# A change to a kernel

A Trainium2 kernel in Tile. Each change is traced through the code before it is run; then its result is given, and at the end why.

## The reference

~~~python
import jax, jax.numpy as jnp
from jax import lax
import numpy as np
D_MODEL = 1024
BATCH = 1
SEQ = 1024
DEPTH = 2
DEC_BATCH = 1
DEC_SEQ = 32
PAST_LEN = 256
CHUNK = 64
N_MIXERS = 2
N_SGU_LAYERS = (DEPTH + 1) // 2
N_POOL_LAYERS = DEPTH // 2
D_SGU = 2 * D_MODEL
SGU_GROUPS = 8
SGU_GROUP_DIM = D_SGU // SGU_GROUPS
SGU_LEN = 128
POOL_WINDOWS = (2, 4, 8, 16)
POOL_GROUPS = len(POOL_WINDOWS)
POOL_GROUP_DIM = D_MODEL // POOL_GROUPS
POOL_MAX_W = max(POOL_WINDOWS)
POOL_STATE = POOL_MAX_W - 1
D_FF = 4 * D_MODEL
N_MOD = 6
EPS = 1e-6
kernel_name = "hybrid_sgu_pool_stream_encoder_step"
def rmsnorm(x, g):
    xf = x.astype(jnp.float32)
    y = xf * lax.rsqrt(jnp.mean(xf * xf, axis=-1, keepdims=True) + EPS)
    return (y * g.astype(jnp.float32)).astype(x.dtype)
def sgu_chunk_mask():
    pos = jnp.arange(SGU_LEN)
    return (pos[None, :] // CHUNK) <= (pos[:, None] // CHUNK)
def sgu_mixer(h, w_in, g_v, w_s, b_s, w_out, T):
    bsz, L, _ = h.shape
    z = jax.nn.gelu(h @ w_in)
    u, v = jnp.split(z, 2, axis=-1)
    v = rmsnorm(v, g_v)
    vr = v.reshape(bsz, L // T, T, SGU_GROUPS, SGU_GROUP_DIM)
    w = w_s[:, :T, :T] * sgu_chunk_mask()[:T, :T].astype(w_s.dtype)
    s = jnp.einsum('gij,bnjgd->bnigd', w, vr)
    s = s + jnp.transpose(b_s[:, :T])[None, None, :, :, None]
    s = s.reshape(bsz, L, D_SGU)
    return (u * s) @ w_out, v
def pool_mixer(h_ext, n_out, w_grp, scale):
    bsz, L, _ = h_ext.shape
    hf = h_ext.astype(jnp.float32)
    csum = jnp.pad(jnp.cumsum(hf, axis=1), ((0, 0), (POOL_MAX_W, 0), (0, 0)))
    rows = jnp.arange(L - n_out, L)
    start = POOL_MAX_W + L - n_out
    outs = []
    for g, w in enumerate(POOL_WINDOWS):
        sl = slice(g * POOL_GROUP_DIM, (g + 1) * POOL_GROUP_DIM)
        win = csum[:, start:start + n_out, sl] - csum[:, start - w:start - w + n_out, sl]
        cnt = jnp.minimum(w, rows + 1).astype(jnp.float32)[None, :, None]
        outs.append(win / cnt)
    pooled = jnp.concatenate(outs, axis=-1) - hf[:, L - n_out:]
    pooled = pooled.astype(h_ext.dtype).reshape(bsz, n_out, POOL_GROUPS, POOL_GROUP_DIM)
    y = jnp.einsum('btgc,gcd->btgd', pooled, w_grp).reshape(bsz, n_out, D_MODEL)
    return y * scale
def trunk(x, c, pool_cache, g_norm, w_ada, b_ada, sgu_w_in, sgu_g_v, sgu_w_s, sgu_b_s,
          sgu_w_out, pool_w_grp, pool_scale, ffn_w_up, ffn_w_down):
    sample = pool_cache is not None
    L = x.shape[1]
    sgu_states, pool_states = [], []
    for i in range(DEPTH):
        mod = jax.nn.silu(c) @ w_ada[i] + b_ada[i]
        sh1, sc1, gt1, sh2, sc2, gt2 = jnp.split(mod[:, None, :], N_MOD, axis=-1)
        h = rmsnorm(x, g_norm[i, 0]) * (1 + sc1) + sh1
        j = i // N_MIXERS
        if i % N_MIXERS == 0:
            T = L if sample else SGU_LEN
            mix, v = sgu_mixer(h, sgu_w_in[j], sgu_g_v[j], sgu_w_s[j], sgu_b_s[j], sgu_w_out[j], T)
            if sample:
                sgu_states.append(v)
        else:
            h_ext = jnp.concatenate([pool_cache[j].astype(h.dtype), h], axis=1) if sample else h
            mix = pool_mixer(h_ext, L, pool_w_grp[j], pool_scale[j])
            pool_states.append(h_ext[:, h_ext.shape[1] - POOL_STATE:])
        x = x + gt1 * rmsnorm(mix, g_norm[i, 1])
        h = rmsnorm(x, g_norm[i, 2]) * (1 + sc2) + sh2
        f = jnp.square(jax.nn.relu(h @ ffn_w_up[i])) @ ffn_w_down[i]
        x = x + gt2 * rmsnorm(f, g_norm[i, 3])
    return x, sgu_states, pool_states
def setup_inputs(seed: int = 0) -> dict:
    key = jax.random.key(seed)
    ks = jax.random.split(key, 20)
    f32 = jnp.float32
    nrm = lambda k, shape, s=1.0: (jax.random.normal(k, shape, f32) * s)
    return {
        "x_prompt": nrm(ks[0], (BATCH, SEQ, D_MODEL)),
        "x_sample": nrm(ks[1], (DEC_BATCH, DEC_SEQ, D_MODEL)),
        "cache_pool": nrm(ks[2], (N_POOL_LAYERS, DEC_BATCH, POOL_STATE, D_MODEL)),
        "c_prompt": nrm(ks[3], (BATCH, D_MODEL)),
        "c_sample": nrm(ks[4], (DEC_BATCH, D_MODEL)),
        "g_norm": 1.0 + nrm(ks[5], (DEPTH, 4, D_MODEL), 0.05),
        "w_ada": nrm(ks[6], (DEPTH, D_MODEL, N_MOD * D_MODEL), 0.5 * D_MODEL ** -0.5),
        "b_ada": nrm(ks[7], (DEPTH, N_MOD * D_MODEL), 0.02),
        "sgu_w_in": nrm(ks[8], (N_SGU_LAYERS, D_MODEL, 2 * D_SGU), D_MODEL ** -0.5),
        "sgu_g_v": 1.0 + nrm(ks[9], (N_SGU_LAYERS, D_SGU), 0.05),
        "sgu_w_s": nrm(ks[10], (N_SGU_LAYERS, SGU_GROUPS, SGU_LEN, SGU_LEN), SGU_LEN ** -0.5),
        "sgu_b_s": 1.0 + nrm(ks[11], (N_SGU_LAYERS, SGU_GROUPS, SGU_LEN), 0.1),
        "sgu_w_out": nrm(ks[12], (N_SGU_LAYERS, D_SGU, D_MODEL), D_SGU ** -0.5),
        "pool_w_grp": nrm(ks[13], (N_POOL_LAYERS, POOL_GROUPS, POOL_GROUP_DIM, POOL_GROUP_DIM), POOL_GROUP_DIM ** -0.5),
        "pool_scale": 1.0 + nrm(ks[14], (N_POOL_LAYERS, D_MODEL), 0.1),
        "ffn_w_up": nrm(ks[15], (DEPTH, D_MODEL, D_FF), D_MODEL ** -0.5),
        "ffn_w_down": nrm(ks[16], (DEPTH, D_FF, D_MODEL), D_FF ** -0.5),
    }
def reference(x_prompt, x_sample, cache_pool, c_prompt, c_sample, g_norm, w_ada, b_ada,
              sgu_w_in, sgu_g_v, sgu_w_s, sgu_b_s, sgu_w_out, pool_w_grp, pool_scale,
              ffn_w_up, ffn_w_down):
    y_prompt, _, pool_p = trunk(x_prompt, c_prompt, None, g_norm, w_ada, b_ada, sgu_w_in,
                                sgu_g_v, sgu_w_s, sgu_b_s, sgu_w_out, pool_w_grp, pool_scale,
                                ffn_w_up, ffn_w_down)
    y_sample, sgu_s, pool_s = trunk(x_sample, c_sample, cache_pool, g_norm, w_ada, b_ada, sgu_w_in,
                                    sgu_g_v, sgu_w_s, sgu_b_s, sgu_w_out, pool_w_grp, pool_scale,
                                    ffn_w_up, ffn_w_down)
    state_pool_prompt = jnp.stack(pool_p, axis=0)
    state_sgu_sample = jnp.stack(sgu_s, axis=0)
    state_pool_sample = jnp.stack(pool_s, axis=0)
    return (y_prompt, y_sample, state_pool_prompt, state_sgu_sample, state_pool_sample)
_drawn_inputs = setup_inputs
def setup_inputs(seed=0):
    import zlib
    import numpy as np
    out = dict(_drawn_inputs(seed))
    spreads = {}
    factors = {}
    for name, (base, spread) in spreads.items():
        noise = np.random.default_rng([zlib.crc32(name.encode()), seed]).standard_normal(out[name].shape)
        drawn = base * np.exp(spread * noise) if base else spread * noise
        out[name] = __import__('jax').numpy.asarray(drawn.astype(out[name].dtype))
    for name, factor in factors.items():
        out[name] = (out[name] * factor).astype(out[name].dtype)
    return out
~~~

## The kernel

This version passes the check below. Parts that the changes do not touch are left out, as marked.

~~~python
from collections import deque
from contextlib import ExitStack
import concourse.bass as bass
import concourse.tile as tile
from concourse import mybir
from concourse.masks import make_identity
from concourse._compat import with_exitstack
F32 = mybir.dt.float32
F32R = mybir.dt.float32r
AF = mybir.ActivationFunctionType
ALU = mybir.AluOpType
AX = mybir.AxisListType
P = 128
D = 1024
KB = D // P
SEQ = 1024
DEC = 32
SGU = 2048
FF = 4096
EPS = 1e-6
HALO = 16
NV = 2
TILES = [(0, 384, 0), (384, 384, 0), (768, 256, DEC)]
NT = len(TILES)
W_SLOTS = 16
RAW_SLOTS = 3
WINDOWS = (2, 4, 8, 16)
# ... lines 28 to 53 left out
):
    nc = tc.nc
    act = nc.scalar.activation
    mm = nc.tensor.matmul
    time = {"pe": 0.0, "dve": 0.0}
    def tick(us):
        time["pe"] += us
        time["dve"] = max(time["dve"], time["pe"] - 4.0)
    def on_dve(op, fixed, rate):
        def run(out, *args, **kw):
            n = 1
            for k in out.shape[1:]:
                n *= k
            time["dve"] += fixed + n / rate
            return op(out, *args, **kw)
        return run
    tt = on_dve(nc.vector.tensor_tensor, 0.16, 930.0)
    stt = on_dve(nc.vector.scalar_tensor_tensor, 0.16, 840.0)
    ts = on_dve(nc.vector.tensor_scalar, 0.1, 930.0)
    def pool(name, **kw):
        return ctx.enter_context(tc.tile_pool(name=name, bufs=1, reuse_waits="tile", **kw))
# ... lines 75 to 78 left out
    dram = pool("dram", space=bass.MemoryType.DRAM)
    ncol = [p + s for _, p, s in TILES]
    segs = [
        [(0, p, 0)] + ([(p, s, 1)] if s else []) for _, p, s in TILES
    ]
    hh = [None] * NT
    hl = [None] * NT
    rows = [
        [(g_norm.rearrange("l f (k p) -> (l f k) p", p=P), 64)],
        [(b_ada.rearrange("l (k p) -> (l k) p", p=P), 96)],
        [
            (c_prompt.rearrange("o (k p) -> (o k) p", p=P), 8),
            (c_sample.rearrange("o (k p) -> (o k) p", p=P), 8),
            (pool_scale.rearrange("o (k p) -> (o k) p", p=P), 8),
            (sgu_g_v.rearrange("o (k p) -> (o k) p", p=P), 16),
        ],
    ]
    vecs = [
        (const if i == 1 else small).tile([P, sum(k for _, k in parts)], F32, name=f"vec{i}")
        for i, parts in enumerate(rows)
    ]
    acc = [const.tile([P, KB, HALO + n], F32, name=f"acc{t}") for t, n in enumerate(ncol)]
    xd = [dram.tile([P, KB, n], F32, name=f"xd{t}") for t, n in enumerate(ncol)]
    vd = dram.tile([SEQ + DEC, SGU], F32, name="vd")
    LAST = [(0, 0, P), (P, 0, P), (ncol[-1] - P, P - DEC, DEC)]
    xsd = dram.tile([DEC, KB, P // DEC, ncol[-1]], F32, name="xsd")
    ident = const.tile([P, P], F32, name="ident")
    make_identity(nc, ident)
    onesr = const.tile([P, P], F32R, name="ones")
    one = work.tile([P, 384], F32, tag="c", bufs=3, name="one")
    nc.vector.memset(one[:, :P], 1.0)
    nc.vector.tensor_copy(onesr, one[:, :P])
    ones = onesr.bitcast(F32)
    squares = small.tile([P, DEC], F32, name="squares")
    nc.vector.tensor_tensor(
        out=squares, in0=ident[:, 0:DEC], in1=ident[:, DEC : 2 * DEC], op=ALU.add
    )
    for i in (2, 3):
        nc.vector.tensor_tensor(
            out=squares, in0=squares, in1=ident[:, i * DEC : (i + 1) * DEC], op=ALU.add
        )
    inv = small.tile([P, 16], F32, name="inv")
    epsT = small.tile([P, 1], F32, name="eps")
    nc.vector.memset(epsT, EPS * D / P)
    for i in range(16):
        nc.vector.memset(inv[:, i : i + 1], 1.0 / (i + 1))
    def A(t, kb, c0=0, w=None):
        w = ncol[t] - c0 if w is None else w
        return acc[t][:, kb, HALO + c0 : HALO + c0 + w]
    def room(part, t, name, dtype=F32):
        return work.tile([P, KB, ncol[t]], dtype, tag=f"h{part}{t}", bufs=1, name=name)
    def ps_up(name):
        return psum.tile([P, 512], F32, tag="pu", bufs=2, name=name)
    def ps_dn(name):
        return psum.tile([P, 512], F32, tag="pd", bufs=3, name=name)
    def ps_ms(name):
        return psum.tile([P, 512], F32, tag="pm", bufs=3, name=name)
    def t_m(name):
        return work.tile([P, 384], F32, tag="m", bufs=3, name=name)
    def t_c(name):
        return work.tile([P, 384], F32, tag="c", bufs=3, name=name)
    def t_st(name):
        return small.tile([P, 4], F32, tag="st", bufs=6, name=name)
    def t_x(name, shape):
        return small.tile(shape, F32, tag="x3", bufs=3, name=name)
    def t_raw(name):
        return work.tile([P, 1024], F32, tag="raw", bufs=RAW_SLOTS, name=name)
    vec_rows = [t_m(f"row{i}") for i in range(3)]
    def load_vectors(i, part):
        at = sum(k for _, k in rows[i][: part.start])
        for ap, k in rows[i][part]:
            nc.scalar.dma_start(vec_rows[i][at : at + k, :P], ap)
            at += k
    csil = small.tile([P, KB, NV], F32, name="csil")
    csil32 = work.tile([P, NV, 256], F32, tag="aa", bufs=2, name="csil32").rearrange(
        "p v (k m) -> p (v k) m", m=32
    )[:, 0:KB, :]
    def turn_conditions():
        raw = vec_rows[2]
        nc.vector.memset(csil32, 0.0)
        act(out=raw[0:16, P : 2 * P], in_=raw[0:16, :P], func=AF.Silu)
        act(out=raw[0:16, 2 * P : 2 * P + 1], in_=epsT[0:16, :], func=AF.Sqrt)
        pt = ps_ms("csilT")
        nc.tensor.transpose(pt[:, 0:16], raw[0:16, P : 2 * P], ident[0:16, 0:16])
        nc.vector.tensor_copy(csil, pt[:, 0:16].rearrange("p (v k) -> p k v", v=NV))
        nc.vector.tensor_copy(csil32[:, :, 0:NV], csil)
    def turn_vectors():
        for raw, v in zip(vec_rows, vecs):
            n = v.shape[1]
            pt = ps_ms("rowT")
            nc.tensor.transpose(pt[:, :n], raw[:n, :P], ident[:n, :n])
            nc.vector.tensor_copy(v, pt[:, :n])
    gT = vecs[0]
# ... lines 172 to 174 left out
    def g_of(l, f):
        return gT[:, (l * 4 + f) * 8 : (l * 4 + f) * 8 + 8]
    ssx = small.tile([P, 9], F32, name="ssx")
    nc.vector.memset(ssx, 1.0)
    shift = small.tile([P, 2, 2, KB, NV], F32, name="shift")
    coef = small.tile([P, 2, 4, NV, KB], F32, name="coef")
    stream = []
    witem = {}
    def add_w(key, ap, shape):
        stream.append(("w", key, ap, shape))
# ... lines 185 to 211 left out
    def add_x(b):
        if b < 8:
            ap = x_prompt[0, b * P : (b + 1) * P, :]
        else:
            ap = x_sample[0]
        stream.append(("x", b, ap, None))
    def v_item(p, q):
        return (
            ("v", p, q),
            sgu_w_in[0][q * 256 : (q + 1) * 256, SGU + p * 512 : SGU + (p + 1) * 512].rearrange(
                "(k p) f -> p k f", p=P
            ),
            (2, 512),
        )
    def w_vpiece(p):
        for q in range(4):
            add_w(*v_item(p, q))
    def w_groups(n):
        gs, _ = mixes[n]
# ... lines 231 to 248 left out
        l, c, _ = passes[n]
# ... lines 250 to 273 left out
    def some_ada(n):
        for _ in range(min(n, len(rest))):
            add, l, j = rest.pop(0)
            add(l, j)
# ... lines 278 to 316 left out
    def in_raw(k):
        kind, key = stream[k][:2]
        return kind != "x" and not (kind == "ada" and k < first_ada)
# ... lines 320 to 326 left out
    def issue():
        while state["issued"] < len(stream):
# ... lines 329 to 337 left out
            else:
                r = work.tile([P, 1024], F32, tag="W", bufs=W_SLOTS, name=f"raw{k}")
# ... lines 340 to 349 left out
    def do_w(key, r):
        wh = work.tile([P, 1024], F32R, tag="W", bufs=W_SLOTS, name="wh_" + "_".join(map(str, key)))
        wl = work.tile([P, 1024], F32R, tag="W", bufs=W_SLOTS, name="wl_" + "_".join(map(str, key)))
        act(out=wh, in_=r, func=AF.Copy)
        witem[key] = (wh, wl)
        if key == ("v", 0, 0):
            late_lo.append(lambda: tt(out=wl, in0=r, in1=wh.bitcast(F32), op=ALU.subtract))
        else:
            tt(out=wl, in0=r, in1=wh.bitcast(F32), op=ALU.subtract)
# ... lines 359 to 411 left out
        def fold():
            x = s[:, :256].rearrange("p (h a j) -> p a h j", h=2, a=4)
            pb = gather(f"adat{l}_{sl}", [x[:, a, :, 0:NV] for a in range(4)])
            ada_finish(
                l, sl // 4, 2 * (sl % 4), pb[:, : 2 * NV].rearrange("p (k v) -> p k v", v=NV)
            )
        pe_folds.append(fold)
    def do_ada(l, sl, q, r, w):
        nq = w // 128
        if q == 0:
            aas = [
                work.tile([P, 512], F32, tag="aa", bufs=2, name=f"aa{l}_{sl}_{w}_{i}")
# ... lines 424 to 441 left out
        if i == 0:
            ada_acc["sums"] = small.tile([P, NV, DEC], F32, tag="sums", bufs=2, name=f"sums{l}_{which}")
        sums = ada_acc["sums"]
# ... lines 445 to 447 left out
        nb = w // DEC
# ... lines 449 to 458 left out
        def fold():
            state["folds"] -= 1
            x = sums.rearrange("p v (k a) -> p a v k", a=4)
            pa = gather(f"ada{l}_{which}", [x[:, a] for a in range(4)])
            ada_finish(l, which, 0, pa[:, : NV * KB].rearrange("p (v k) -> p k v", v=NV))
        defer(fold, fold_lag[0])
    fold_lag = [3.0]
    def defer(step, us=None):
        at = 0.0 if us is None else max(time["pe"], time["dve"]) + us
        deferred.append((at, step))
    def run_deferred(force=False):
        n = len(deferred)
        while n > 0 and (force or deferred[0][0] <= time["pe"]):
            deferred.pop(0)[1]()
            n -= 1
    def x_squares(b, r):
        nr = P if b < 8 else DEC
        act(
            out=junk[:nr, :, :P],
            in_=r[:nr],
            func=AF.Square,
            accum_out=ssx[:nr, b : b + 1],
        )
    def x_turn(b, r):
        t = min(b // 3, 2)
        c0 = (b - 3 * t) * P
        nr = P if b < 8 else DEC
        for half in range(2):
# ... lines 487 to 499 left out
    def do_x(b, r):
        x_squares(b, r)
        if b < 3:
            x_turn(b, r)
        else:
            x_turns.append(lambda: x_turn(b, r))
    def stream_ready():
        k = state["next"]
        if k >= len(stream):
            return False
        if stream[k][0] == "w":
            i = wpos[stream[k][1]] - W_SLOTS // 2
            return i < 0 or worder[i] in wdone
        return True
# ... lines 514 to 534 left out
    def folds_hold(kind, key):
        if kind not in ("ada", "wide"):
            return False
        ns = 4 if kind == "ada" else 2
        return key[2] == 0 and key[1] % ns == 0 and state["folds"] > 1
    def stream_waits():
        kind, key = stream[state["next"]][:2]
        if kind == "w":
            return bool(fillers) and wpos[key] > state["used"] + 5 and time["dve"] > time["pe"] + 1.0
        if folds_hold(kind, key):
            return True
        return kind in ("ada", "wide") and time["dve"] > time["pe"] + 0.5
    def need_w(key):
        state["used"] = max(state["used"], wpos[key])
        while key not in witem:
            assert stream_ready(), key
            stream_step()
        return witem[key]
    def need_ada(l, which):
        k = max(ada_last[(l, which * 4 + i)] for i in range(4))
        while state["next"] <= k:
            assert stream_ready()
            stream_step()
        run_deferred(True)
        run_deferred(True)
    def w_finish(key):
        wdone.add(key)
# ... lines 562 to 565 left out
        def open_(f):
            return force or gates.get(f[0], 0.0) <= time["pe"]
# ... lines 568 to 586 left out
    def weave(streams=1):
        if streams:
            n = 0
            run_deferred()
            while n < streams and stream_ready() and not stream_waits():
                stream_step()
                n += 1
        while time["dve"] < time["pe"] and fillers:
            if not pull():
                break
    def finish(tag):
        while any(f[0] == tag for f in fillers):
            pull(True)
    def spread(t, ss, tag, out, dg):
        npr, nsm = TILES[t][1], TILES[t][2]
        blk = [(c * P, P) for c in range(npr // P)] + ([(npr, nsm)] if nsm else [])
        nb = len(blk)
        ms, r0, q = t_st(f"ms_{tag}"), t_st(f"r0_{tag}"), t_st(f"q_{tag}")
# ... lines 605 to 608 left out
        stt(out=q[:, :nb], in0=q[:, :nb], scalar=-0.5, in1=ms[:, :nb], op0=ALU.mult, op1=ALU.mult)
        stt(out=r0[:, :nb], in0=q[:, :nb], scalar=1.5, in1=r0[:, :nb], op0=ALU.add, op1=ALU.mult)
        yield False
        pb = ps_ms(f"pb_{tag}")
        for b, (c0, w) in enumerate(blk):
            act(out=dg[:w, c0 : c0 + w], in_=ident[:w, :w], func=AF.Copy, scale=r0[:w, b : b + 1])
        for b, (c0, w) in enumerate(blk):
# ... lines 616 to 618 left out
    class Stat:
        def __init__(self, t, tag, split=True):
            self.t, self.tag, self.n, self.split = t, tag, ncol[t], split
        def square(self, k, src=None):
# ... lines 623 to 650 left out
            if k + w == KB and self.split:
                self.parts = [
                    work.tile([P, 384], F32R, tag=g, bufs=3, name=f"s{g}_{self.tag}") for g in "cm"
# ... lines 654 to 664 left out
        def finish(self, out):
# ... lines 666 to 672 left out
            r = work.tile([P, 384], F32, tag="rr", bufs=2, name=f"r_{self.tag}")[:, :n]
# ... lines 674 to 679 left out
            yield False
    def residual(st, l, cf, tag, out, store=True, stat=True):
        t = st.t
        n = ncol[t]
        xos = {}
        def load(k2):
            xos[k2] = t_x(f"xo_{tag}_{k2}", [P, 2, n])
            nc.sync.dma_start(xos[k2], xd[t][:, 2 * k2 : 2 * k2 + 2, :])
# ... lines 688 to 691 left out
        for half in range(2):
# ... lines 693 to 714 left out
        out.append(st2)
    def modulate(st, l, cf, sh, keep=False):
        t = st.t
        got = []
        yield from st.finish(got)
        yield from apply(t, l, cf, sh, got[0])
    def apply(t, l, cf, sh, r, keep=False):
        hh[t] = room("h", t, f"hh{l}_{cf}_{t}", F32R)
        hl[t] = room("l", t, f"hl{l}_{cf}_{t}", F32R)
# ... lines 724 to 726 left out
        for part in parts:
# ... lines 728 to 753 left out
    def first_norm(t):
        n = ncol[t]
        nb = 3
        cp = t_c(f"r_h0_{t}")
        got = []
        yield from spread(t, ssx[:, 3 * t : 3 * t + nb], f"h0_{t}", got, cp)
        act(out=cp[:, :n], in_=got[0][:, :n], func=AF.Copy)
        yield "statistics"
        yield from apply(t, 0, 0, 0, cp, keep=True)
    def products(ps, n, terms):
        last = len(terms) - 1
        tick(3 * len(terms) * (0.004 + n / 2265.0))
        for i, (wh, wl, rh, rl) in enumerate(terms):
            mm(ps[:, :n], wh, rh, start=i == 0, stop=False)
            mm(ps[:, :n], wh, rl, start=False, stop=False)
            mm(ps[:, :n], wl, rh, start=False, stop=i == last)
    ssqv = small.tile([P, 9, 4], F32, name="ssqv")
# ... lines 771 to 793 left out
    def v_end(ps, p, b):
        m = P if b < 8 else DEC
        vt = t_x(f"vt{p}_{b}", [P, 512])
        z = ps
        if b == 8:
            act(out=vt[:m, :], in_=ps[m : 2 * m, :], func=AF.Copy)
            tt(out=vt[:m, :], in0=vt[:m, :], in1=ps[:m, :], op=ALU.add)
            z = vt
        act(out=vt[:m, :], in_=z[:m, :], func=AF.Gelu_apprx_tanh)
        act(out=ps[:m, :], in_=vt[:m, :], func=AF.Square, accum_out=ssqv[:m, b, p : p + 1])
        nc.sync.dma_start(vd[b * P : b * P + m, p * 512 : (p + 1) * 512], vt[:m, :])
    def statistics(h):
        while next(h) != "statistics":
            pass
    def stream_to(kind, key):
        k = max(i for i, s in enumerate(stream) if s[0] == kind and s[1] == key)
        while state["next"] <= k:
            stream_step()
        run_deferred()
# ... lines 813 to 832 left out
    def early_end(bs):
        for b in bs:
            v_end(early_ps[b], 0, b)
    def conditions(q):
        stream_to("ada", (0, 4 + q, 1))
        stream_to("ada", (0, q, 1))
        pe_folds.pop(0)()
# ... lines 840 to 882 left out
        ps = ps_ms("pv0_5")
# ... lines 884 to 894 left out
        for _ in h2:
            pass
    hs = []
    for half in range(2):
        x = work.tile([P, 384], F32R, tag="rr", bufs=2, name=f"hs{half}")[:, : 8 * DEC].rearrange(
# ... lines 900 to 905 left out
    rv = small.tile([P, 9], F32, name="rv")
    rms = small.tile([P, 9, 2], F32, name="rms")
    def v_rms(t):
        c = slice(3 * t, 3 * t + 3)
        x, m, q = rv[:, c], rms[:, c, 0], rms[:, c, 1]
        nc.vector.tensor_reduce(out=x, in_=ssqv[:, c, :], op=ALU.add, axis=AX.X)
        ts(m, x, 1.0 / SGU, EPS, op0=ALU.mult, op1=ALU.add)
        act(out=x, in_=m, func=AF.Sqrt)
        nc.vector.reciprocal(out=x, in_=x)
        tt(out=q, in0=x, in1=x, op=ALU.mult)
        stt(out=q, in0=q, scalar=-0.5, in1=m, op0=ALU.mult, op1=ALU.mult)
        stt(out=x, in0=q, scalar=1.5, in1=x, op0=ALU.add, op1=ALU.mult)
# ... lines 918 to 921 left out
        ps = ps_dn(f"pv{p}_{b}")
# ... lines 923 to 951 left out
    def flush():
        while pending:
            pending.pop(0)()
    def t_hid(kind, name):
        return work.tile([P, 384], F32R, tag="h" + kind, bufs=5, name=name)
    def split(dst_hi, dst_lo, src, n):
        act(out=dst_hi[:, :n], in_=src[:, :n], func=AF.Copy)
        tt(out=dst_lo[:, :n], in0=src[:, :n], in1=dst_hi[:, :n].bitcast(F32), op=ALU.subtract)
    def accumulate(t, d, ps, first):
        n = ncol[t]
        if first:
            act(out=A(t, d), in_=ps[:, :n], func=AF.Copy)
        else:
            tt(out=A(t, d), in0=A(t, d), in1=ps[:, :n], op=ALU.add)
    def up_terms(wkey, t):
        wh, wl = need_w(wkey)
        return [
            (wh[:, k * P : (k + 1) * P], wl[:, k * P : (k + 1) * P], hh[t][:, k, :], hl[t][:, k, :])
            for k in range(KB)
        ]
    sgu_stack = ExitStack()
    sgu = sgu_stack.enter_context(tc.tile_pool(name="sgu", bufs=1, reuse_waits="tile"))
    def sgu_group(g):
        wt = sgu.tile([P, P], F32, tag="wt", bufs=2, name=f"wt{g}")
        nc.sync.dma_start(wt, sgu_w_s[0, g])
        bb = sgu.tile([P, P], F32, tag="bs", bufs=2, name=f"bs{g}")
        nc.scalar.dma_start(bb, sgu_b_s[0, g].partition_broadcast(P))
        def turn():
            pt = ps_ms(f"wsT{g}")
            nc.tensor.transpose(pt[:, :P], wt, ident)
            nc.vector.tensor_copy(wt, pt[:, :P])
            nc.vector.memset(wt[64:P, 0:64], 0.0)
        return wt, bb, [turn]
    def sgu_item(p, t, mix, after):
        gs, tiles = mixes[p]
        last = t == tiles[-1]
        n = ncol[t]
        col0, npr, nsm = TILES[t]
# ... lines 990 to 992 left out
        def inputs(g):
            vl = vls[g] = t_x(f"vl{g}_{t}", [P, 3, 256])
            nc.sync.dma_start(
                vl[:, :nch, :],
                vd[col0 : col0 + npr, g * 256 : (g + 1) * 256].rearrange("(c p) d -> p c d", p=P),
            )
            if nsm:
                nc.gpsimd.memset(vl[:, nch, :], 0.0)
                nc.sync.dma_start(
                    vl[:nsm, nch, :], vd[SEQ : SEQ + nsm, g * 256 : (g + 1) * 256]
                )
        def factors(g):
            wt, _, turn = mix[g]
            while turn:
                turn.pop()()
            wr = wrs[g] = t_m(f"wr{g}_{t}")
            for c in range(nch):
                b = col0 // P + c
                ts(wr[:, c * P : (c + 1) * P], wt, rv[:, b : b + 1], None, op0=ALU.mult)
            if nsm:
                nc.vector.memset(wr[:, npr : npr + nsm], 0.0)
                ts(wr[:nsm, npr : npr + nsm], wt[:nsm, :nsm], rv[:nsm, 8:9], None, op0=ALU.mult)
        us = []
        def up(g, k):
            if k == 0:
                inputs(g)
            ps = ps_up(f"pu{g}_{t}_{k}")
            products(ps, n, up_terms(("u", p, g, k), t))
            if k == 0:
                factors(g)
            if last:
                w_finish(("u", p, g, k))
            u = t_m(f"u{g}_{t}_{k}")
            act(out=u[:, :n], in_=ps[:, :n], func=AF.Gelu_apprx_tanh)
            us.append(u)
        def gate(g):
# ... lines 1029 to 1050 left out
            for k, sp in enumerate(sps):
                f = 2 * g + k
                s = t_c(f"s{g}_{t}_{k}")
                stt(
                    out=s[:, :npr].rearrange("p (c j) -> p c j", j=P),
                    in0=sp[:, :npr].rearrange("p (c j) -> p c j", j=P),
                    scalar=gvT[:, f : f + 1],
                    in1=bb.unsqueeze(1).broadcast_to([P, nch, P]),
# ... lines 1059 to 1061 left out
                if nsm:
                    stt(
                        out=s[:, npr : npr + nsm],
                        in0=sp[:, npr : npr + nsm],
                        scalar=gvT[:, f : f + 1],
                        in1=bb[:, :nsm],
# ... lines 1068 to 1074 left out
        def down():
            for d in range(KB):
                ps = ps_dn(f"po{gs[0]}_{t}_{d}")
                terms = []
                for j, (a, b) in enumerate(hid):
                    wh, wl = need_w(("o", p, gs[j // 2], d // 4))
                    o = (j % 2) * 512 + (d % 4) * P
                    terms.append((wh[:, o : o + P], wl[:, o : o + P], a[:, :n], b[:, :n]))
                products(ps, n, terms)
                accumulate(t, d, ps, gs[0] == 0)
                if d == 0 and after is not None:
                    st = Stat(t, f"rs_{t}")
                if after is not None:
                    st.square(d)
                if last and d % 4 == 3:
                    for g in gs:
                        w_finish(("o", p, g, d // 4))
                weave(d % 2)
            if after is not None:
                after(st)
        for j in range(4):
            up(gs[j // 2], j % 2)
# ... lines 1097 to 1102 left out
    def ffn_item(p, t, after):
        l, c, tiles = passes[p]
        last = t == tiles[-1]
        n = ncol[t]
        hid = []
        def up(j):
            ps = ps_up(f"pf{l}_{c}_{t}_{j}")
            products(ps, n, up_terms(("up", p, j), t))
            if last:
                w_finish(("up", p, j))
            r = t_m(f"r{l}_{c}_{t}_{j}")
            act(out=r[:, :n], in_=ps[:, :n], func=AF.Relu)
            a, b = t_hid("h", f"fh{l}_{c}_{t}_{j}"), t_hid("l", f"fl{l}_{c}_{t}_{j}")
            act(out=r[:, :n], in_=r[:, :n], func=AF.Square)
            split(a, b, r, n)
            hid.append((a, b))
        def down():
            for d in range(KB):
                ps = ps_dn(f"pg{l}_{c}_{t}_{d}")
                wh, wl = need_w(("dn", p, d // 2))
                terms = []
                for j in range(4):
                    o = j * 256 + (d % 2) * P
                    a, b = hid[j]
                    terms.append((wh[:, o : o + P], wl[:, o : o + P], a[:, :n], b[:, :n]))
                products(ps, n, terms)
                accumulate(t, d, ps, c == 0)
                if d == 0 and after is not None:
                    st = Stat(t, f"rf{l}_{t}", l == 0 or t < NT - 1)
                if after is not None:
                    st.square(d)
                    if l == 1 and t == NT - 1:
                        scale_last(d)
                        if d in (2, 4, 6):
                            turn_last(d - 2)
                            turn_last(d - 1)
                if last and d % 2 == 1:
                    w_finish(("dn", p, d // 2))
                weave(d % 2)
            if after is not None:
                after(st)
        for j in range(4):
            up(j)
            weave()
            if j == 0:
                flush()
        pending.append(down)
    last_ps = {}
    def scale_last(d):
        t = NT - 1
        if d == 0:
            last_ps["x"], last_ps["raw"] = (
                room(part, 0, f"xlast_{part}").rearrange("p k n -> p (k n)").rearrange(
                    "p (b d) -> p b d", d=D
                )
                for part in "hl"
            )
            src = xsd.rearrange("c k q n -> c (k q) n")
            for i, (c0, r0, nr) in enumerate(LAST):
                for r1 in range(r0, r0 + nr, DEC):
                    nc.sync.dma_start(
                        last_ps["raw"][r1 : r1 + DEC, i, :].rearrange("p (m n) -> p m n", n=DEC),
                        src[:, :, c0 + r1 : c0 + r1 + DEC],
                    )
        if d in (3, 4, 5):
            i, r0, nr = d - 3, LAST[d - 3][1], LAST[d - 3][2]
            nc.vector.transpose(
                out=last_ps["x"][r0 : r0 + nr, i, :], in_=last_ps["raw"][r0 : r0 + nr, i, :]
            )
        for c0, w, v in segs[t]:
            a = A(t, d, c0, w)
            act(out=a, in_=a, func=AF.Copy, scale=coef[:, 1, 3, v, d : d + 1])
    def turn_last(d):
        half = d // 4
        for i, (c0, _, _) in enumerate(LAST):
            if d % 4 == 0:
                take = ps_up if half == 0 and i < 2 else (ps_ms if half == 0 or i < 2 else ps_dn)
                last_ps[(i, half)] = take(f"yT{i}_{half}")
            nc.tensor.transpose(
                last_ps[(i, half)][:, (d % 4) * P : (d % 4 + 1) * P], A(NT - 1, d, c0, P), ident
            )
    def mix_to_ffn(st, l):
        t = st.t
        out = []
        need_ada(l, 2)
        yield from residual(st, l, 1, f"r1_{l}_{t}", out)
        if l == 1 and t == NT - 1:
            for q in range(P // DEC):
                nc.sync.dma_start(xsd[:, :, q, :], acc[t][DEC * q : DEC * (q + 1), :, HALO:])
        need_ada(l, 4)
        yield from modulate(out[0], l, 2, 3)
    def to_ffn0(st):
        fillers.append((f"ffn0_{st.t}", mix_to_ffn(st, 0)))
    for p, (gs, tiles) in enumerate(mixes):
        mix = {g: sgu_group(g) for g in gs}
        for t in tiles:
            sgu_item(p, t, mix, to_ffn0 if gs[-1] == 7 else None)
    sgu_stack.close()
    late = pool("late")
    pool_ext = {}
    def to_pool(st):
        t = st.t
        n = ncol[t]
        npr, nsm = TILES[t][1], TILES[t][2]
        def run():
            need_ada(0, 5)
            out = []
            yield from residual(st, 0, 3, f"r2_0_{t}", out)
            need_ada(1, 1)
            got = []
            yield from out[0].finish(got)
            r = got[0]
            if nsm:
                ext = t_m("ext")
                pool_ext["e"] = ext.rearrange("p (k c) -> p k c", k=KB)
                for half in range(2):
                    cr = t_x(f"cache{half}", [P, 512])
                    nc.sync.dma_start(cr[:15, :], cache_pool[0, 0, :, half * 512 : (half + 1) * 512])
                    pt = ps_ms(f"cacheT{half}")
                    for i in range(4):
                        k = half * 4 + i
                        nc.tensor.transpose(
                            pt[:, i * 16 : i * 16 + 15], cr[:15, i * P : (i + 1) * P], ident[:15, :15]
                        )
                    nc.vector.tensor_copy(
                        pool_ext["e"][:, half * 4 : half * 4 + 4, 1:16],
                        pt[:, :64].rearrange("p (a b) -> p a b", a=4)[:, :, 0:15],
                    )
                nc.vector.memset(pool_ext["e"][:, :, 0:1], 0.0)
                yield False
            for k in range(KB):
                for c0, w, v in segs[t]:
                    a = A(t, k, c0, w)
                    stt(
                        out=a,
                        in0=a,
                        scalar=coef[:, 1, 0, v, k : k + 1],
                        in1=r[:, c0 : c0 + w],
                        op0=ALU.mult,
                        op1=ALU.mult,
                    )
                    dst = a if v == 0 else pool_ext["e"][:, k, 16 : 16 + w]
                    act(
                        out=dst,
                        in_=a,
                        func=AF.Identity,
# ... lines 1249 to 1252 left out
            if t == 0:
                nc.vector.memset(acc[0][:, :, 0:HALO], 0.0)
            if t + 1 < NT:
                nc.vector.tensor_copy(acc[t + 1][:, :, 0:HALO], acc[t][:, :, n : n + HALO])
            yield 0.5 if t == NT - 1 else False
# ... lines 1258 to 1276 left out
            for src, w, dst0, nm in parts:
                for g in range(4):
# ... lines 1279 to 1293 left out
                    body = cur[:, :, HALO:]
                    hsrc = src[:, 2 * g : 2 * g + 2, HALO:]
                    dst = acc[t][:, 2 * g : 2 * g + 2, HALO + dst0 : HALO + dst0 + w]
                    win = WINDOWS[g]
                    first = t == 0
                    if first:
# ... lines 1300 to 1305 left out
                        tt(
                            out=dst[:, :, 0:win],
                            in0=cur[:, :, HALO : HALO + win],
                            in1=hsrc[:, :, 0:win],
                            op=ALU.subtract,
                        )
                    o = win if first else 0
                    stt(
                        out=dst[:, :, o:],
                        in0=body[:, :, o:],
                        scalar=1.0 / win,
# ... lines 1317 to 1322 left out
            for g in range(4):
# ... lines 1324 to 1327 left out
                else:
                    wg = late.tile([P, 2, 256], F32, tag="wg", bufs=1, name=f"wg{t}_{g}")
                nc.sync.dma_start(wg, pool_w_grp[0, g].rearrange("(k p) d -> p k d", p=P))
                pss = []
                for e in range(2):
                    ps = ps_dn(f"pp{t}_{g}_{e}")
                    for k in range(2):
                        mm(ps[:, :n], wg[:, k, e * P : (e + 1) * P], A(t, 2 * g + k), start=k == 0, stop=k == 1)
                    pss.append(ps)
                for e in range(2):
# ... lines 1338 to 1341 left out
        fillers.append((f"ffn1_{t}", run()))
    def run_ffn(l, after):
        for p, (pl, c, tiles) in enumerate(passes):
            if pl != l:
                continue
            for t in tiles:
                if c == 0:
                    if any(f[0] == f"ffn{l}_{t}" for f in fillers):
                        flush()
                    finish(f"ffn{l}_{t}")
                ffn_item(p, t, after if c == 7 else None)
    run_ffn(0, to_pool)
    def to_out(st):
        t = st.t
        col0, npr, nsm = TILES[t]
        blocks = [
            (c * P, P, y_prompt[0, col0 + c * P : col0 + (c + 1) * P, :]) for c in range(npr // P)
        ]
        if nsm:
            blocks.append((npr, nsm, y_sample[0]))
        def last():
            turn_last(KB - 2)
            pn = ps_dn("pn_last")
            nb = len(LAST)
            for k in (0, KB - 1):
                if k > 0:
                    turn_last(KB - 1)
                for i, (c0, _, _) in enumerate(LAST):
                    mm(
                        pn[:, 2 * i : 2 * i + 2],
                        st.sq[:, k, c0 : c0 + P],
                        ones[:, 0:2],
                        start=k == 0 and i == 0,
                        stop=k > 0 and i == nb - 1,
                        skip_group_check=True,
                    )
            sums = pn[:, : 2 * nb].rearrange("p (b c) -> p b c", c=2)[:, :, 0]
            r, q = (t_st(f"{x}_last")[:, :nb] for x in ("r", "q"))
            act(out=r, in_=sums, func=AF.Abs_reciprocal_sqrt, scale=1.0 / D)
            tt(out=q, in0=r, in1=r, op=ALU.mult)
            stt(out=q, in0=sums, scalar=-0.5 / D, in1=q, op0=ALU.mult, op1=ALU.mult)
            stt(out=r, in0=q, scalar=1.5, in1=r, op0=ALU.add, op1=ALU.mult)
            xt = last_ps["x"]
            dsts = [dst for _, _, dst in blocks]
            for i, (_, r0, nr) in enumerate(LAST):
                rows = slice(r0, r0 + nr)
                for half in range(2):
                    d = slice(half * 512, half * 512 + 512)
                    stt(
                        out=xt[rows, i, d],
                        in0=last_ps[(i, half)][rows, :],
                        scalar=r[rows, i : i + 1],
                        in1=xt[rows, i, d],
                        op0=ALU.mult,
                        op1=ALU.add,
                    )
                    nc.sync.dma_start(dsts[i][:, d], xt[rows, i, d])
            yield False
        def run():
            need_ada(1, 5)
            if t == NT - 1:
                yield from last()
                return
            yield from residual(st, 1, 3, f"r2_1_{t}", [], store=False, stat=False)
            turned = room("h", t, f"turned{t}")
            dst = y_prompt[0, col0 : col0 + npr, :].rearrange(
                "(b i) (k q c) -> q k i b c", i=DEC, q=P // DEC, c=DEC
            )
            for k in range(KB):
                time["dve"] += 0.1 + npr / 930.0
                nc.vector.transpose(out=turned[:, k, :], in_=A(t, k))
                for q in range(P // DEC):
                    (nc.gpsimd if q == 3 else nc.sync).dma_start(
                        dst[q, k],
                        turned[DEC * q : DEC * (q + 1), k, :].rearrange("p (b c) -> p b c", c=DEC),
                    )
                yield False
        fillers.append((f"out_{t}", run()))
    run_ffn(1, to_out)
    flush()
    for t in range(NT):
        finish(f"out_{t}")
_INS = [
# ... lines 1425 to 1428 left out
_OUTS = [
# ... lines 1430 to 1435 left out
def kernel(**inputs):
# ... lines 1437 to 1445 left out
    for name in _INS:
        a = _np.ascontiguousarray(inputs[name])
        arrays[f"in_{name}_dram"] = a
        args.append(
            nc.dram_tensor(
# ... lines 1451 to 1453 left out
    for i, (shape, dtype) in enumerate(_OUTS):
        dt = _mybir.dt.from_np(_np.dtype(dtype))
        args.append(nc.dram_tensor(f"out_{i}_dram", shape, dt, kind="ExternalOutput").ap())
    with _tile.TileContext(nc) as tc:
        tile_stream_encoder_step(tc, *args)
    r = _run(nc, [arrays], core_ids=[0])
    return tuple(r.results[0][f"out_{i}_dram"] for i in range(len(_OUTS)))
~~~

## The check

Each version is built for the chip and then run in the instruction-level simulator with its race detector on. The run must end, and the outputs must be finite and agree with the reference within bounds. A version can fail by a data race, a semaphore race, a deadlock, NaN or inf, wrong values, a read of memory that it has not written, or a refusal by the build. The simulator fills memory that was never written with NaN and refuses most reads of bytes that still belong to an earlier tile. Tile gives a tile its slot at its first write; tiles of one tag take their slots in the order in which the code first writes them, while other ready work may be reordered; a deadlock over slots is found when the kernel is built.

## Change 1, to the kernel above

~~~diff
--- before.py
+++ after.py
@@ -100,7 +100,7 @@
     acc = [const.tile([P, KB, HALO + n], F32, name=f"acc{t}") for t, n in enumerate(ncol)]
     xd = [dram.tile([P, KB, n], F32, name=f"xd{t}") for t, n in enumerate(ncol)]
     vd = dram.tile([SEQ + DEC, SGU], F32, name="vd")
-    LAST = [(0, 0, P), (P, 0, P), (ncol[-1] - P, P - DEC, DEC)]
+    LAST = (0, P)
     xsd = dram.tile([DEC, KB, P // DEC, ncol[-1]], F32, name="xsd")
     ident = const.tile([P, P], F32, name="ident")
     make_identity(nc, ident)
@@ -1120,13 +1120,15 @@
             for d in range(KB):
                 ps = ps_dn(f"pg{l}_{c}_{t}_{d}")
                 wh, wl = need_w(("dn", p, d // 2))
+                final = l == 1 and t == NT - 1 and after is not None
                 terms = []
                 for j in range(4):
                     o = j * 256 + (d % 2) * P
                     a, b = hid[j]
                     terms.append((wh[:, o : o + P], wl[:, o : o + P], a[:, :n], b[:, :n]))
                 products(ps, n, terms)
-                accumulate(t, d, ps, c == 0)
+                with tc.issue_after(last_ps["turned"]) if final and d == 5 else ExitStack():
+                    accumulate(t, d, ps, c == 0)
                 if d == 0 and after is not None:
                     st = Stat(t, f"rf{l}_{t}", l == 0 or t < NT - 1)
                 if after is not None:
@@ -1141,6 +1143,8 @@
                 weave(d % 2)
             if after is not None:
                 after(st)
+        if l == 1 and c == 6 and t == NT - 1:
+            load_last()
         for j in range(4):
             up(j)
             weave()
@@ -1148,39 +1152,60 @@
                 flush()
         pending.append(down)
     last_ps = {}
+    def load_last():
+        raw = room("l", 0, "xlast_l").rearrange("p k n -> p (k n)")
+        src = xsd.rearrange("c k q n -> c (k q) n")
+        for i, c0 in enumerate(LAST):
+            for r1 in range(0, P, DEC):
+                nc.sync.dma_start(
+                    raw[r1 : r1 + DEC, i * D : (i + 1) * D].rearrange("p (m n) -> p m n", n=DEC),
+                    src[:, :, c0 + r1 : c0 + r1 + DEC],
+                )
+        for g in range(P // DEC):
+            nc.sync.dma_start(
+                raw[DEC * g : DEC * (g + 1), 2 * D : 2 * D + 256].rearrange(
+                    "p (m n) -> p m n", n=DEC
+                ),
+                src[:, 8 * g : 8 * (g + 1), TILES[-1][1] :],
+            )
+        last_ps["raw"] = raw
     def scale_last(d):
         t = NT - 1
         if d == 0:
-            last_ps["x"], last_ps["raw"] = (
-                room(part, 0, f"xlast_{part}").rearrange("p k n -> p (k n)").rearrange(
-                    "p (b d) -> p b d", d=D
-                )
-                for part in "hl"
-            )
-            src = xsd.rearrange("c k q n -> c (k q) n")
-            for i, (c0, r0, nr) in enumerate(LAST):
-                for r1 in range(r0, r0 + nr, DEC):
-                    nc.sync.dma_start(
-                        last_ps["raw"][r1 : r1 + DEC, i, :].rearrange("p (m n) -> p m n", n=DEC),
-                        src[:, :, c0 + r1 : c0 + r1 + DEC],
-                    )
-        if d in (3, 4, 5):
-            i, r0, nr = d - 3, LAST[d - 3][1], LAST[d - 3][2]
-            nc.vector.transpose(
-                out=last_ps["x"][r0 : r0 + nr, i, :], in_=last_ps["raw"][r0 : r0 + nr, i, :]
-            )
+            last_ps["x"] = room("h", 0, "xlast_h").rearrange("p k n -> p (k n)")
+        if d in (1, 2, 3):
+            c = slice((d - 1) * D, min(d * D, 2 * D + 256))
+            last_ps["turned"] = nc.vector.transpose(
+                out=last_ps["x"][:, c], in_=last_ps["raw"][:, c]
+            ).ins
+        if d == KB - 1:
+            for c0, w, v in segs[t]:
+                a = A(t, d, c0, w)
+                ts(a, a, coef[:, 1, 3, v, d : d + 1], None, op0=ALU.mult)
+            return
         for c0, w, v in segs[t]:
             a = A(t, d, c0, w)
             act(out=a, in_=a, func=AF.Copy, scale=coef[:, 1, 3, v, d : d + 1])
     def turn_last(d):
         half = d // 4
-        for i, (c0, _, _) in enumerate(LAST):
+        for i, c0 in enumerate(LAST):
             if d % 4 == 0:
-                take = ps_up if half == 0 and i < 2 else (ps_ms if half == 0 or i < 2 else ps_dn)
-                last_ps[(i, half)] = take(f"yT{i}_{half}")
+                last_ps[(i, half)] = (ps_up if half == 0 else ps_ms)(f"yT{i}_{half}")
             nc.tensor.transpose(
                 last_ps[(i, half)][:, (d % 4) * P : (d % 4 + 1) * P], A(NT - 1, d, c0, P), ident
             )
+        if d == 0:
+            last_ps["s"] = ps_ms("yTs")
+        q = d // 2 * DEC
+        mm(
+            last_ps["s"][q : q + DEC, d % 2 * P : d % 2 * P + P],
+            A(NT - 1, d, TILES[-1][1], DEC),
+            ident,
+            start=True,
+            stop=True,
+            tile_position=(0, q),
+            skip_group_check=True,
+        )
     def mix_to_ffn(st, l):
         t = st.t
         out = []
@@ -1362,40 +1387,61 @@
         def last():
             turn_last(KB - 2)
             pn = ps_dn("pn_last")
-            nb = len(LAST)
+            cols = [slice(c0, c0 + P) for c0 in LAST]
             for k in (0, KB - 1):
-                if k > 0:
-                    turn_last(KB - 1)
-                for i, (c0, _, _) in enumerate(LAST):
+                for i in range(2):
                     mm(
                         pn[:, 2 * i : 2 * i + 2],
-                        st.sq[:, k, c0 : c0 + P],
+                        st.sq[:, k, cols[i]],
                         ones[:, 0:2],
                         start=k == 0 and i == 0,
-                        stop=k > 0 and i == nb - 1,
+                        stop=False,
                         skip_group_check=True,
                     )
-            sums = pn[:, : 2 * nb].rearrange("p (b c) -> p b c", c=2)[:, :, 0]
-            r, q = (t_st(f"{x}_last")[:, :nb] for x in ("r", "q"))
+                for q in range(0, P, DEC):
+                    mm(
+                        pn[q : q + DEC, 4:6],
+                        st.sq[:, k, npr:],
+                        ones[:, 0:2],
+                        start=k == 0,
+                        stop=k > 0,
+                        tile_position=(0, q),
+                        skip_group_check=True,
+                    )
+            turn_last(KB - 1)
+            sums = pn[:, :6].rearrange("p (b c) -> p b c", c=2)[:, :, 0]
+            r, q = (t_st(f"{x}_last")[:, :3] for x in ("r", "q"))
             act(out=r, in_=sums, func=AF.Abs_reciprocal_sqrt, scale=1.0 / D)
             tt(out=q, in0=r, in1=r, op=ALU.mult)
             stt(out=q, in0=sums, scalar=-0.5 / D, in1=q, op0=ALU.mult, op1=ALU.mult)
             stt(out=r, in0=q, scalar=1.5, in1=r, op0=ALU.add, op1=ALU.mult)
             xt = last_ps["x"]
-            dsts = [dst for _, _, dst in blocks]
-            for i, (_, r0, nr) in enumerate(LAST):
-                rows = slice(r0, r0 + nr)
+            for i in range(2):
                 for half in range(2):
                     d = slice(half * 512, half * 512 + 512)
+                    x = xt[:, i * D + half * 512 : i * D + half * 512 + 512]
                     stt(
-                        out=xt[rows, i, d],
-                        in0=last_ps[(i, half)][rows, :],
-                        scalar=r[rows, i : i + 1],
-                        in1=xt[rows, i, d],
+                        out=x,
+                        in0=last_ps[(i, half)],
+                        scalar=r[:, i : i + 1],
+                        in1=x,
                         op0=ALU.mult,
                         op1=ALU.add,
                     )
-                    nc.sync.dma_start(dsts[i][:, d], xt[rows, i, d])
+                    nc.sync.dma_start(blocks[i][2][:, d], x)
+            x = xt[:, 2 * D : 2 * D + 256]
+            stt(
+                out=x,
+                in0=last_ps["s"][:, :256],
+                scalar=r[:, 2:3],
+                in1=x,
+                op0=ALU.mult,
+                op1=ALU.add,
+            )
+            for g in range(P // DEC):
+                nc.scalar.dma_start(
+                    blocks[2][2][:, g * 256 : (g + 1) * 256], x[DEC * g : DEC * (g + 1), :]
+                )
             yield False
         def run():
             need_ada(1, 5)
~~~

### Trace

1. Hunks in order.
 - `LAST` becomes `(0, P)`: two column starts instead of three triples.
 - `down()` of `ffn_item`: `accumulate` at `d == 5` of the final item is put under `tc.issue_after(last_ps["turned"])`.
 - `load_last()` is called at `l == 1`, `c == 6`, `t == 2`. It writes `xlast_l` (tag `hl0`, one slot) by DMA from `xsd`.
 - `scale_last`: `xlast_h` (tag `hh0`) is filled by transposes at d = 1, 2, 3, and d = 7 is scaled by `ts` instead of ScalarE.
 - `turn_last`: two transposes per d, plus a 32-row matmul into `yTs` (tag `pm`) at `tile_position=(0, q)`.
 - `last()`: `pn_last` (tag `pd`) gets columns 0:4 from full matmuls and 4:6 from four 32-column tiles. Then come the factors, five `stt` and the output DMAs.

2. `LAST`: does any reader still unpack triples? `turn_last`, `load_last` and `last()` all now iterate plain starts. For t = 2, `TILES` gives npr = 256, nsm = 32 and n = 288, so the starts 0 and 128 cover the prompt part and 256:288 is the sample part.

3. `issue_after`: is `last_ps["turned"]` set at its read? It is set in `scale_last(1..3)` of the same `down()`, and read at d = 5. `final` needs `after is not None`, which is true only at c = 7. The instruction is the d = 3 transpose on VectorE, and the `tt` in `accumulate` is on VectorE and later in code, so the edge points backwards in program order. No cycle is made by it.

4. `load_last`, indices. `xsd[c, k, q, n]` is written from `acc[t][32q + c, k, HALO + n]`, in `mix_to_ffn` for t = 2, which `finish("ffn1_2")` completes in code before c = 0's item. `src[c, m, n]` with m = 4k + q is channel 32m + c.
 First trip: i = 0, r1 = 0 puts channel 32m + c, token n into `raw[c, 32m + n]`. Last: i = 1, r1 = 96 fills columns 1024:2048 of rows 96:128 with tokens 224:256.
 Sample: g = 3 puts `src[:, 24:32, 256:288]` in rows 96:128, columns 2048:2304. The room has 8 × 384 = 3072 columns, so 2304 fit. Every byte read by the transposes is written.

5. Is slot `hl0` still needed by tile 0's `up_terms`? `passes` is not printed, so the order of tile 0's last c = 7 item against tile 2's c = 6 item is unseen. If tile 0 came later, the first write of `xlast_l` would wait for the release of `hl[0]`. The DMA's only consumers are the transposes in tile 2's c = 7 `down()`, so other work need not wait on it. Not shown to fail; left as a small risk.

6. The transposes. d = 1 takes 0:1024, d = 2 takes 1024:2048 and d = 3 takes 2048:min(3072, 2304). VectorE transposes 32×32 blocks, so `x[r1 + a, i*1024 + 32m + b]` is token c0 + r1 + a, channel 32m + b. In the sample part, row 32g + a holds token a, channels 256g to 256g + 255. That agrees with the output slice `g * 256 : (g + 1) * 256`. `xlast_h` competes with `turned0` for `hh0`, but it did in the passing code as well; the earlier first write at d = 1 waits only for that tile's output DMAs or precedes it. No read uses the wrong name.

7. `scale_last(7)`: `ts` with a [P,1] SBUF scalar, in place, on VectorE, is legal. `st.square(7)` stands before it in code, so the squares see unscaled values as before. `turn_last(7)` reads afterwards.

8. PSUM slots at the end. `pu`: `yT0_0`, `yT1_0` (2 of 2). `pm`: `yTs`, `yT0_1`, `yT1_1` (3 of 3). The replaced code also held three in `pm` (`yT2_0` and the two second halves). `pd`: only `pn_last`, against two tiles formerly. The pressure does not grow.

9. `yTs`: d = 0 writes rows 0:32, columns 0:128; d = 3 writes rows 32:64, columns 128:256; d = 7 writes rows 96:128, columns 128:256. The product is A.T times the identity, [32, 128]. Each has `start=True`, and d = 1 therefore clears the bits of d = 0's columns in quadrant 0. Does it matter? Nothing is later added to those columns, and the Trainium skill's PSUM page says a clear leaves data alone. Column tile q matches output partition q, as the TensorE rule asks. This place holds.

10. `pn_last`, run by hand. All matmuls go to one bank, and the queue keeps their order.
 k = 0, i = 0: `start=k == 0 and i == 0` is True; 128 output rows, so bits of all four quadrants are cleared, then columns 0:2 are written and set.
 k = 0, i = 1: start False; bits of 2:4 are clear, so overwrite and set.
 k = 0, q = 0: `pn[0:32, 4:6]` with `start=k == 0`, True.
 What does this clear? By the Trainium skill's "PSUM — Partial Sum Buffer", a `first_mm` matmul clears the whole 2 KiB bank on each 32-partition quadrant it writes, not merely its own columns. So in rows 0:32 the bits of columns 0:4 go clear; then 4:6 are set.
 q = 32, 64, 96 do the same to the other quadrants. After k = 0, columns 0:4 hold the k = 0 sums as data, but with every bit clear.

11. k = 7, i = 0: start False onto columns 0:2 with clear bits. The rule is overwrite where clear, so the k = 0 sum is discarded. i = 1 likewise for 2:4. Then q = 0..96 have start False onto 4:6, whose bits are set: these add correctly. `skip_group_check=True` stands on every one of these calls, so the group check does not object.
 Could another instruction restore the first sums? Between the k = 7 matmuls and `act(out=r, in_=sums, ...)` there is only `turn_last(KB - 1)`, in other banks. No.

12. The size of the error. `square` is partly left out, so how the sums of d = 0..6 are distributed is not visible, but `last()` reads only slices 0 and 7 for the whole statistic. The removed code summed both with a single start. Now `sums[:, 0:2]` contain slice 7 alone. If slice 0 carries seven of eight channel blocks, the sum is about one eighth and r about 2.8 times too large. The `tt`/`stt` refinement uses the same short sum, so it does not repair r. The value remains positive and finite.

13. The remainder. `stt` has one PSUM input and one SBUF input each, which is allowed. `r[:, 2:3]` is filled in all 128 rows, since each q tile writes its quadrant. The sample output is right; prompt tokens 768 to 1023 get the wrong factor on the FFN branch. The output DMAs read after their `stt` by Tile's tracking.

14. Weighing. The lost k = 0 sums follow from printed flags on every schedule. The unseen pass order in step 5 and the builder's acceptance of the new column tiles are only possibilities. The forecast is finite but wrong values in the last 256 rows of `y_prompt`.

Verdict before the run: it gives wrong values (chance of passing: 5 in 100).

### Result

The version gave wrong values.

~~~text
output 0 (1, 1024, 1024): relative error 2.295e-01 (under 2e-2 is asked for); farthest at (0, 884, 135): -10.212706565856934 for -4.213946342468262
output 1 (1, 32, 1024): relative error 5.382e-07 (under 2e-2 is asked for); farthest at (0, 4, 395): 0.36085671186447144 for 0.36086127161979675
output 2 (1, 1, 15, 1024): relative error 5.735e-07 (under 2e-2 is asked for); farthest at (0, 0, 4, 600): -2.8728883266448975 for -2.8728833198547363
output 3 (1, 1, 32, 2048): relative error 5.964e-07 (under 2e-2 is asked for); farthest at (0, 0, 12, 783): 6.96449089050293 for 6.964483261108398
output 4 (1, 1, 15, 1024): relative error 4.907e-07 (under 2e-2 is asked for); farthest at (0, 0, 4, 353): 2.3370368480682373 for 2.3370416164398193
~~~

## Trying a fix

Steps 10 and 11 found it. Output 0's 2.295e-01, farthest at token 884 within 768 to 1023, is the prompt sums losing slice 0 to `start=k == 0`; output 1's 5.382e-07 shows columns 4:6 intact. The sample tiles must not clear again.

~~~diff
--- before.py
+++ after.py
@@ -1404,5 +1404,5 @@
                         st.sq[:, k, npr:],
                         ones[:, 0:2],
-                        start=k == 0,
+                        start=False,
                         stop=k > 0,
                         tile_position=(0, q),
~~~

The first matmul, k = 0 and i = 0, covers 128 rows and clears the bank in all four quadrants. The sample tiles then overwrite clear columns 4:6 at k = 0 and add at k = 7, while the bits of 0:4 stay set. No slot or buffer changes. `yTs` never accumulates, so its starts are harmless. The remaining risk is a fault in prompt rows that the wrong factor hid. Chance of passing: 95 in 100.

The patched version passed the check.

The run confirms that the sample tiles need no clear of their own; the patched version was not run on a chip. The patch cures the fault: with the only clear at k = 0, i = 0, the k = 7 matmuls add to the prompt columns. It gives up no other part of the change. The change's other hunks were not tested alone.

## Why change 1 failed

The rule that decides comes from the Trainium skill's page on PSUM: a `first_mm` matmul clears the written-bits of the whole bank in each quadrant it writes. The old code was protected because one matmul alone, the first, had `start` True, and the others overwrote and then added. A chip would be harmed as well: the page gives this clearing as measured on trn2, with wrong numbers and no error.

The trace in hindsight. The forecast was right. Steps 10 and 11 decided it, and the result confirms step 13: the sample output is right and the farthest prompt element lies in the last 256 rows.

Step 12's "about one eighth" and "r about 2.8 times too large" were conditional on the partly omitted `square`; the result gives no figure for r.

The order of `passes` that step 5 asks about is not printed and stays unknown; the version was built and ran to its end, which shows only that no deadlock over `hl0` came of it. That step's "other work need not wait on it" looks at the consumers alone and leaves out later DMAs on the `nc.sync` queue, which could be held behind a waiting one. The acceptance of the column tiles is settled, since the patched version keeps them and passed.

In step 6, "precedes it" was left as an alternative, not traced; the runs show no fault there.

To carry over. When matmuls write a PSUM bank in which an accumulation is still open, check every `start` flag against the whole bank in each quadrant written, not just the columns named; here, with `skip_group_check=True`, the group check did not object.
